# A change to a kernel

A Trainium2 kernel in Tile for eight cores. Each change is traced through the code before it is run; then its result is given, and at the end why.

## The inputs

From the reference program:

~~~python
D_MODEL = 1024
BATCH = 1
SEQ = 512
DEPTH = 1
FOX_HEADS = 8
FOX_HEAD_DIM = 64
FOX_WIDTH = FOX_HEADS * FOX_HEAD_DIM
FOX_Q_BLOCK = 128
MOBA_HEADS = 8
MOBA_HEAD_DIM = 64
MOBA_WIDTH = MOBA_HEADS * MOBA_HEAD_DIM
MOBA_BLOCK = 256
MOBA_TOPK = 3
MOBA_Q_CHUNK = 16
MLSTM_HEADS = 4
MLSTM_QK_DIM = 64
MLSTM_V_DIM = 128
MLSTM_QK_WIDTH = MLSTM_HEADS * MLSTM_QK_DIM
MLSTM_V_WIDTH = MLSTM_HEADS * MLSTM_V_DIM
MLSTM_CHUNK = 64
MLSTM_CONV = 4
N_BRANCHES = 3
BRANCH_WIDTH = 512
RMS_EPS = 1e-6
NEG = -1e30
SPLIT_SIZES = (
    FOX_WIDTH, FOX_WIDTH, FOX_WIDTH, FOX_WIDTH, FOX_HEADS,
    MOBA_WIDTH, MOBA_WIDTH, MOBA_WIDTH, MOBA_WIDTH,
    2 * MLSTM_QK_WIDTH, MLSTM_V_WIDTH, MLSTM_V_WIDTH, MLSTM_V_WIDTH,
    MLSTM_HEADS, MLSTM_HEADS,
    N_BRANCHES * D_MODEL,
)
IN_WIDTH = int(sum(SPLIT_SIZES))
SPLIT_POINTS = tuple(int(v) for v in np.cumsum(SPLIT_SIZES)[:-1])
kernel_name = "hybrid_fox_moba_mlstm_gated_parallel"
_drawn_inputs = setup_float32
def setup_float32(seed: int = 0) -> dict:
    key = jax.random.key(0)
    ks = jax.random.split(key, 12)
    f32 = jnp.float32
    x = jax.random.normal(ks[0], (BATCH, SEQ, D_MODEL), f32)
    norm_g = 1.0 + 0.02 * jax.random.normal(ks[1], (DEPTH, D_MODEL), f32)
    w_in = jax.random.normal(ks[2], (DEPTH, D_MODEL, IN_WIDTH), f32) * D_MODEL ** -0.5
    fox_b_f = (jnp.linspace(1.0, 4.0, FOX_HEADS, dtype=f32)[None, :]
               + 0.05 * jax.random.normal(ks[3], (DEPTH, FOX_HEADS), f32))
    mlstm_conv_w = jax.random.normal(ks[4], (DEPTH, MLSTM_CONV, 2 * MLSTM_QK_WIDTH), f32) * MLSTM_CONV ** -0.5
    mlstm_b_i = 0.1 * jax.random.normal(ks[5], (DEPTH, MLSTM_HEADS), f32)
    mlstm_b_f = (jnp.linspace(3.0, 6.0, MLSTM_HEADS, dtype=f32)[None, :]
                 + 0.05 * jax.random.normal(ks[6], (DEPTH, MLSTM_HEADS), f32))
    mlstm_head_g = 1.0 + 0.02 * jax.random.normal(ks[7], (DEPTH, MLSTM_V_WIDTH), f32)
    w_branch = jax.random.normal(ks[8], (DEPTH, N_BRANCHES, BRANCH_WIDTH, D_MODEL), f32) * BRANCH_WIDTH ** -0.5
    w_out = jax.random.normal(ks[9], (DEPTH, D_MODEL, D_MODEL), f32) * (0.5 * D_MODEL ** -0.5)
    final_norm_g = 1.0 + 0.02 * jax.random.normal(ks[10], (D_MODEL,), f32)
    return {"x": x, "norm_g": norm_g, "w_in": w_in, "fox_b_f": fox_b_f,
            "mlstm_conv_w": mlstm_conv_w, "mlstm_b_i": mlstm_b_i, "mlstm_b_f": mlstm_b_f,
            "mlstm_head_g": mlstm_head_g, "w_branch": w_branch, "w_out": w_out,
            "final_norm_g": final_norm_g}
def setup_float32(seed=0):
    import zlib
    import numpy as np
    out = dict(_drawn_inputs(seed))
    spreads = {}
    factors = {'norm_g': 7.118, 'mlstm_b_i': 8.0, 'mlstm_head_g': 8.0, 'final_norm_g': 2.92}
    for name, (base, spread) in spreads.items():
        noise = np.random.default_rng([zlib.crc32(name.encode()), seed]).standard_normal(out[name].shape)
        drawn = base * np.exp(spread * noise) if base else spread * noise
        out[name] = __import__('jax').numpy.asarray(drawn.astype(out[name].dtype))
    for name, factor in factors.items():
        out[name] = (out[name] * factor).astype(out[name].dtype)
    return out
def setup_inputs():
    return {k: jnp.asarray(v).astype(jnp.bfloat16) for k, v in setup_float32(0).items()}
~~~

## The kernel

This version passes the check below.

~~~python
import numpy as np
import concourse.bass as bass
from concourse import mybir
ALU = mybir.AluOpType
AF = mybir.ActivationFunctionType
ET = mybir.EngineType
BF = mybir.dt.bfloat16
F32 = mybir.dt.float32
FH = mybir.dt.float16
AX = mybir.AxisListType
NEG = -1e30
GROUP = [list(range(8))]
OFF = dict(aq=0, ak=512, av=1024, az=1536, af=2048, bq=2056, bk=2568, bv=3080, bz=3592,
           cq=4104, ck=4360, cv=4616, co=5128, cz=5640, ci=6152, cf=6156, g=6160)
def input_shard_spec():
    e = ("core_a", "core_b", "hbm")
    h = ("core_a", "core_b")
    return {
        "x": (None, e, None),
        "fox_b_f": (None, e),
        "mlstm_b_i": (None, h),
        "mlstm_b_f": (None, h),
        "mlstm_head_g": (None, e),
        "w_branch": (None, None, None, e),
    }
def _tables():
    rows = np.zeros((8, 512), np.float16)
    sel = np.zeros((8, 8), np.float32)
    k = np.arange(512, dtype=np.float32)
    for h in range(8):
        rows[h] = (2.0 ** -(h + 1.0)) * k
        sel[h, h // 2 * 2:h // 2 * 2 + 2] = 1.0
    return rows, sel
def kernel(tc, ins, outs):
    nc = tc.nc
    V, S, P, T, D = nc.vector, nc.scalar, nc.gpsimd, nc.tensor, nc.sync
    x = ins["x"][0]
    w = ins["w_in"][0]
    rows_np, sel_np = _tables()
    t_rows = nc.inline_tensor(rows_np, name="t_rows")
    t_sel = nc.inline_tensor(sel_np, name="t_sel")
    def after(inst, dep, sync=True):
        kind = mybir.DependencyClass.Sync if sync else mybir.DependencyClass.NoSync
        tc.add_manual_dep(inst.ins, dep.ins.name, mybir.DependencyInfo(kind, mybir.DependencyReason.DATA), reason="hold")
    with tc.sbuf_pool(name="sb", bufs=1) as pool, tc.psum_pool(name="ps", bufs=8) as pp, \
            tc.manual_schedule(engines={ET.PE, ET.Activation, ET.DVE, ET.SP}):
        def sb(shape, dt=BF, name=None):
            return pool.tile(shape, dt, name=name)
        def ps(shape=(128, 512), dt=F32):
            return pp.tile(list(shape), dt, name="ps", tag="ps")
        def allgather(out, src, stream):
            with tc.collective(replica_groups=GROUP, shared_outs=[out], sems=1, stream=stream) as cc:
                (recv,) = cc.sems
                send = cc.remote_dma_broadcast_einops(out, src, remote_sem=recv, repeat="R p f -> S p R f")
                cc.wait_inc(recv, send, acquire=[out])
            return send
        kF = sb([128, 512], FH, name="kF")
        qF = sb([128, 512], FH, name="qF")
        kM = sb([128, 512], FH, name="kM")
        qM = sb([128, 512], FH, name="qM")
        xs = sb([64, 1024], name="xs")
        gn8 = sb([8, 128], name="gn8")
        S.dma_start(out=xs[:], in_=x[:, :])
        S.dma_start(out=gn8[:], in_=ins["norm_g"][0].rearrange("(k p) -> k p", p=128))
        pid = D.partition_id()
        hp = pid // 2
        wv = sb([128, 8, 208], name="wv")
        def wfload(eng, n, o):
            eng.dma_start(out=wv[:, :, 192 + n * 8:200 + n * 8], in_=w[:, o:o + 8].rearrange("(k p) c -> p k c", p=128))
        wfload(S, 0, OFF["af"])
        S.preload_act_table_set("natural_log_exp_and_others")
        ones_f = sb([128, 128], F32, name="ones_f")
        V.memset(ones_f[:], 1.0)
        zero_f = sb([128, 128], F32, name="zero_f")
        V.memset(zero_f[:], 0.0)
        idf = sb([128, 128], F32, name="idf")
        tri = sb([128, 128], FH, name="tri")
        ones_h = sb([128, 128], FH, name="ones_h")
        V.memset(ones_h[:], 1.0)
        wrm = sb([128, 512], name="wrm")
        V.memset(wrm[:], 1.0)
        for t in (kM, qM, kF, qF):
            V.memset(t[64:128, :], 0.0)
        mask = sb([128, 128], name="mask")
        maskT = sb([128, 128], name="maskT")
        P.affine_select(idf[:], ones_f[:], [[1, 128]], ALU.is_equal, 0.0, base=0, channel_multiplier=-1)
        idh = sb([128, 128], FH, name="idh")
        idb = sb([128, 128], name="idb")
        P.affine_select(maskT[:], zero_f[:], [[1, 128]], ALU.is_ge, NEG, base=0, channel_multiplier=-1)
        P.affine_select(mask[:], zero_f[:], [[-1, 128]], ALU.is_ge, NEG, base=0, channel_multiplier=1)
        tri_i = P.affine_select(tri[:], ones_h[:], [[1, 128]], ALU.is_ge, 0.0, base=0, channel_multiplier=-1)
        brow = sb([128, 3], name="brow")
        for j, nm in enumerate(("fox_b_f", "mlstm_b_f", "mlstm_b_i")):
            after(P.dma_start(out=brow[:, j:j + 1], in_=ins[nm][:, :].broadcast_to([128, 1])), tri_i, False)
        ones_r = sb([1, 128], name="ones_r")
        mhalf = sb([128, 4], F32, name="mhalf")
        lnc = sb([128, 3], F32, name="lnc")
        def wload(dst, off, width):
            return D.dma_start(out=dst, in_=w[:, bass.ds(off, width)].rearrange("(k p) c -> p k c", p=128))
        for n, c in enumerate(("av", "bv", "cv")):
            wload(wv[:, :, n * 64:(n + 1) * 64], pid * 64 + OFF[c], 64)
        wfload(D, 1, OFF["ci"])
        wc = sb([128, 8, 128], name="wc")
        wload(wc[:, :, 0:64], hp * 64 + OFF["cq"], 64)
        w_hold = wload(wc[:, :, 64:128], hp * 64 + OFF["ck"], 64)
        cw = sb([4, 128], name="cw")
        cwd = ins["mlstm_conv_w"][0]
        D.dma_start(out=cw[:, 0:64], in_=cwd[:, bass.ds(hp * 64, 64)])
        D.dma_start(out=cw[:, 64:128], in_=cwd[:, bass.ds(hp * 64 + 256, 64)])
        wq = sb([128, 8, 128], name="wq")
        wload(wq[:, :, 0:64], pid * 64 + OFF["aq"], 64)
        wload(wq[:, :, 64:128], pid * 64 + OFF["bq"], 64)
        wk = sb([128, 8, 128], name="wk")
        wload(wk[:, :, 0:64], pid * 64 + OFF["ak"], 64)
        wload(wk[:, :, 64:128], pid * 64 + OFF["bk"], 64)
        D.dma_start(out=kM[64:65, :], in_=t_rows[bass.ds(pid, 1), :])
        sel = sb([128, 8], F32, name="sel")
        D.dma_start(out=sel[:], in_=t_sel[bass.ds(pid, 1), :].broadcast_to([128, 8]))
        grow = sb([1, 64], name="grow")
        D.dma_start(out=grow[:], in_=ins["mlstm_head_g"][:, :])
        wz = sb([128, 8, 256], name="wz")
        for n, c in enumerate(("co", "az", "bz", "cz")):
            wload(wz[:, :, n * 64:(n + 1) * 64], pid * 64 + OFF[c], 64)
        wg = sb([128, 3, 8, 128], name="wg")
        for n in (2, 0, 1):
            wload(wg[:, n], pid * 128 + (OFF["g"] + n * 1024), 128)
        wbr = ins["w_branch"][0]
        wbc = sb([128, 8, 128], name="wbc")
        for h in range(2):
            D.dma_start(out=wbc[h * 64:(h + 1) * 64], in_=wbr[2].rearrange("(r p) d -> p r d", p=64))
        wba = sb([128, 8, 128], name="wba")
        for n in range(2):
            D.dma_start(out=wba[n * 64:(n + 1) * 64], in_=wbr[n].rearrange("(r p) d -> p r d", p=64))
        wo = sb([128, 8, 1024], name="wo")
        wor = ins["w_out"][0].rearrange("(r p) e -> p r e", p=128)
        for q in range(4):
            D.dma_start(out=wo[:, 2 * q:2 * q + 2], in_=wor[:, 2 * q:2 * q + 2])
        xe = sb([128, 2, 256], name="xe")
        gfin = sb([128, 256], name="gfin")
        for q in range(4):
            D.dma_start(out=xe[q * 32:(q + 1) * 32], in_=x[:, q * 256:(q + 1) * 256].rearrange("(h t) e -> t h e", h=2))
            D.dma_start(out=gfin[q * 32:(q + 1) * 32],
                        in_=ins["final_norm_g"][q * 256:(q + 1) * 256].rearrange("(o e) -> o e", o=1).broadcast_to([32, 256]))
        cqs = sb([128, 515], name="cqs")
        va = sb([128, 4, 3, 65], name="va")
        warm = ps()
        for j in range(6):
            T.matmul(warm[:], wrm[:, 0:128], wrm[:], start=True, stop=True)
        gcol = sb([128, 8], F32, name="gcol")
        gcol_p = ps((128, 8), BF)
        ss1 = sb([64, 2], F32, name="ss1")
        jka = sb([64, 512], name="jka")
        jkb = sb([64, 512], name="jkb")
        S.activation(jka[:], xs[:, 0:512], AF.Square, accum_out=ss1[:, 0:1])
        V.memset(lnc[:, 1:2], float(np.log(32.0)))
        V.tensor_tensor_reduce(jkb[:], xs[:, 512:1024], xs[:, 512:1024], 1.0, 1024e-6, ALU.mult, ALU.add, accum_out=ss1[:, 1:2])
        V.tensor_copy(idh[:], idf[:])
        V.tensor_copy(idb[:], idf[:])
        V.memset(ones_r[:], 1.0)
        V.memset(mhalf[:], -0.5)
        V.memset(lnc[:, 0:1], float(np.log(2.0)))
        V.memset(lnc[:, 2:3], 1024e-6)
        ln1 = sb([64, 1], F32, name="ln1")
        rs1 = sb([64, 1], F32, name="rs1")
        S.activation(ln1[:], ss1[:, 0:1], AF.Ln, bias=ss1[:, 1:2])
        S.activation(rs1[:], ln1[:], AF.Exp, bias=lnc[0:64, 1:2], scale=-0.5)
        T.transpose(gcol_p[:], gn8[:], idb[0:8, 0:8])
        dgs = sb([64, 64], FH, name="dgs")
        V.tensor_scalar(dgs[:], idh[0:64, 0:64], rs1[:], None, ALU.mult)
        V.tensor_copy(gcol[:], gcol_p[:])
        x_p = ps((128, 8, 64))
        for k in range(8):
            T.matmul(x_p[:, k], xs[:, k * 128:(k + 1) * 128], dgs[:], start=True, stop=True)
        hT = [sb([128, 8, 4, 64], FH, name=f"hT{h}") for h in range(2)]
        for h in range(2):
            hs = sb([128, 4, 64], FH, name=f"hs{h}")
            ev = V.tensor_tensor(hs[:], x_p[:, h * 4:h * 4 + 4], gcol[:, h * 4:h * 4 + 4].unsqueeze(2).broadcast_to([128, 4, 64]), ALU.mult)
            allgather(hT[h][:].rearrange("p r k t -> p r (k t)"), hs[:].rearrange("p k t -> p (k t)"), f"h{h}")
        after(w_hold, ev)
        V.memset(qF[64:66, :], 1.0)
        V.memset(qF[64:65, :], 64.0)
        V.memset(qM[64:65, :], 1.0)
        for t in (kF, kM):
            V.memset(t[96:97, :], 64.0)
        V.memset(cqs[:, 0:3], 0.0)
        V.memset(va[:, :, :, 64:65], 2.0)
        pair4 = sb([128, 4, 32], F32, name="pair4")
        V.tensor_reduce(pair4[:, 0, :], idf[:].rearrange("p (q t) -> p t q", q=4), AX.X, ALU.add)
        for q in range(1, 4):
            V.tensor_copy(pair4[:, q, :], pair4[:, 0, :])
        def hk(k):
            return hT[k // 4][:, :, k % 4, :]
        def tok_mm(out, i, rhs, ks, stop):
            for k in ks:
                for e in range(2):
                    T.matmul(out[e * 64:(e + 1) * 64], hT[k // 4][:, 2 * i + e, k % 4, :], rhs[:, k, :], start=(k == 0),
                             stop=(stop and k == 7))
        warm2 = ps()
        for j in range(7):
            T.matmul(warm2[:], wrm[:, 0:128], wrm[:], start=True, stop=True)
        a_p = [ps((128, 208)) for i in range(4)]
        for half in range(2):
            for i in range(4):
                tok_mm(a_p[i], i, wv, range(half * 4, half * 4 + 4), True)
        fcol = sb([128, 3, 4], F32, name="fcol")
        vpid = V.partition_id()
        vhp = V.snap(vpid // 2)
        f16 = sb([128, 16, 4], F32, name="f16")
        for i in range(4):
            V.tensor_copy(f16[:, :, i], a_p[i][:, 192:208])
        for j, o in enumerate((vpid, vhp + 12, vhp + 8)):
            V.tensor_scalar(fcol[:, j:j + 1, :], f16[:, bass.ds(o, 1), :], brow[:, j:j + 1], None, ALU.add)
        fl = fcol[:, 0:2, :]
        nab = sb([128, 2, 4], F32, name="nab")
        V.scalar_tensor_tensor(nab[:], fl, -1.0, fl, ALU.mult, ALU.min)
        eab = sb([128, 2, 4], F32, name="eab")
        S.activation(eab[:], nab[:], AF.Exp)
        lab = sb([128, 2, 4], F32, name="lab")
        S.activation(lab[:], eab[:], AF.Ln, bias=1.0)
        lf = sb([128, 2, 4], F32, name="lf")
        V.scalar_tensor_tensor(lf[:], fl, 0.0, lab[:], ALU.min, ALU.subtract)
        lfh = sb([128, 2, 2, 4], FH, name="lfh")
        V.tensor_copy(lfh[:, 0], lf[:])
        V.tensor_tensor(lfh[:, 1], lf[:], lfh[:, 0], ALU.subtract)
        S.preload_act_table_set("exp_and_others")
        for i in range(4):
            S.activation(va[:, i, :, 0:64], a_p[i][:, 0:192].rearrange("p (n c) -> p n c", c=64), AF.Copy)
        cwc = sb([128, 4], F32, name="cwc")
        cw_p = ps((128, 4), BF)
        T.transpose(cw_p[:], cw[:], idb[0:4, 0:4])
        V.tensor_copy(cwc[:], cw_p[:])
        dg = sb([128, 4, 128], name="dg")
        for j in range(4):
            V.tensor_scalar(dg[:, j, :], idb[:], cwc[:, j:j + 1], None, ALU.mult)
        def proj(wt):
            q = ps()
            for k in range(8):
                T.matmul(q[:], wt[:, k, :], hk(k), start=(k == 0), stop=(k == 7))
            return q
        cq_p = proj(wc)
        S.activation(cqs[:, 3:515], cq_p[:], AF.Copy)
        c_p = ps((128, 2, 4))
        for z in range(2):
            T.matmul(c_p[:], tri[:], lfh[:, z], start=(z == 0), stop=False)
            for j in range(1, 4):
                T.matmul(c_p[:, :, j:4], ones_h[:], lfh[:, z, :, 0:4 - j], start=False, stop=(z == 1 and j == 3))
        C = sb([128, 2, 4], F32, name="C")
        V.tensor_copy(C[:], c_p[:])
        a_c = sb([128, 4], F32, name="a_c")
        V.tensor_tensor(a_c[:], fcol[:, 2, :], C[:, 1, :], ALU.subtract)
        ah = sb([128, 2, 4], FH, name="ah")
        V.tensor_copy(ah[:, 0], a_c[:])
        V.tensor_tensor(ah[:, 1], a_c[:], ah[:, 0], ALU.subtract)
        sp = sb([128, 4, 2], FH, name="sp")
        V.tensor_scalar(sp[:, :, 0], C[:, 0, :], -1.0 / 64, None, ALU.mult)
        hi64 = sb([128, 4], F32, name="hi64")
        V.tensor_scalar(hi64[:], sp[:, :, 0], 64.0, None, ALU.mult)
        V.scalar_tensor_tensor(sp[:, :, 1], C[:, 0, :], -1.0, hi64[:], ALU.mult, ALU.subtract)
        q_p = proj(wq)
        S.activation(qM[0:64, :], q_p[64:128, :], AF.Copy, scale=0.125)
        u_p = ps()
        for j in range(4):
            T.matmul(u_p[:], dg[:, j, :], cqs[:, j:j + 512], start=(j == 0), stop=(j == 3))
        ut = sb([128, 512], F32, name="ut")
        S.activation(ut[:], u_p[:], AF.Tanh, scale=0.5)
        V.tensor_scalar(qF[0:64, :], q_p[0:64, :], 0.125, None, ALU.mult)
        ab_p = ps()
        for j in range(4):
            for z in range(2):
                T.matmul(ab_p[:, j * 128:(j + 1) * 128], ah[:, z, j:j + 1].broadcast_to([128, 128]), idh[:], start=(z == 0),
                         stop=(z == 1))
        Mb = sb([128, 512], F32, name="Mb")
        V.tensor_tensor_scan(Mb[:], zero_f[:, 0:1].broadcast_to([128, 512]), ab_p[:], 0.0, ALU.add, ALU.max)
        sp_p = ps((2, 512))
        for j in range(4):
            T.matmul(sp_p[:, j * 128:(j + 1) * 128], sp[:, j, :], idh[:], start=True, stop=True)
        S.activation(kF[64:66, :], sp_p[:], AF.Copy)
        k_p = proj(wk)
        Wm = [sb([128, 512 - j * 128], name=f"Wm{j}") for j in range(4)]
        Mc = [sb([128, 128], F32, name=f"Mc{j}") for j in range(4)]
        for j in range(4):
            V.tensor_scalar(Mc[j][:], Mb[:, j * 128:(j + 1) * 128], a_c[:, j:j + 1], 0.0, ALU.subtract, ALU.max)
        qC = sb([64, 512], name="qC")
        kC = sb([64, 512], name="kC")
        V.scalar_tensor_tensor(qC[:], ut[0:64, :], 1.0, u_p[0:64, :], ALU.add, ALU.mult)
        V.scalar_tensor_tensor(kC[:], ut[64:128, :], 1.0, u_p[64:128, :], ALU.add, ALU.mult)
        Md = sb([128, 4, 128], F32, name="Md")
        mt = sb([128, 4], F32, name="mt")
        P.tensor_tensor(Md[:], Mb[:].rearrange("p (j t) -> p j t", j=4), idf[:].unsqueeze(1).broadcast_to([128, 4, 128]), ALU.mult)
        n = 64
        while n:
            P.tensor_tensor(Md[:, :, 0:n], Md[:, :, 0:n], Md[:, :, n:2 * n], ALU.add)
            n //= 2
        P.tensor_tensor(mt[:], Md[:, :, 0], C[:, 1, :], ALU.add)
        for j in range(4):
            S.activation(Wm[j][:, 0:128], Mc[j][:], AF.Exp, scale=-1.0)
            P.affine_select(Wm[j][:, 0:128], Wm[j][:, 0:128], [[1, 128]], ALU.is_ge, 0.0, base=0, channel_multiplier=-1)
            if j < 3:
                S.activation(Wm[j][:, 128:], Mb[:, (j + 1) * 128:512], AF.Exp, bias=a_c[:, j:j + 1], scale=-1.0)
            if j == 0:
                S.activation(kM[0:64, :], k_p[64:128, :], AF.Copy)
        V.tensor_copy(kF[0:64, :], k_p[0:64, :])
        AT = {}
        def s_max(n, qA, kA):
            negm = sb([128, 4], F32, name=f"negm{n}")
            for i in range(4):
                s_p = ps((128, (i + 1) * 128))
                T.matmul(s_p[:], qA[0:66, i * 128:(i + 1) * 128], kA[0:66, 0:(i + 1) * 128], start=True, stop=False)
                T.matmul(s_p[:, i * 128:(i + 1) * 128], idb[:], mask[:], start=False, stop=True)
                V.tensor_reduce(negm[:, i:i + 1], s_p[:], AX.X, ALU.max, negate=True)
            negh = sb([128, 4], FH, name=f"negh{n}")
            V.tensor_scalar(negh[:], negm[:], 1.0 / 64, None, ALU.mult)
            AT[n] = negh
        def m_row(n, qA):
            m_p = ps((1, 512))
            for i in range(4):
                T.matmul(m_p[:, i * 128:(i + 1) * 128], AT[n][:, i:i + 1], idh[:], start=True, stop=True)
            S.activation(qA[96:97, :], m_p[:], AF.Copy)
        pT = {n: sb([128, 4, 512], name=f"pT{n}") for n in range(2)}
        def s_exp(n, qA, kA):
            for j in range(4):
                s_p = ps((128, 512 - j * 128))
                T.matmul(s_p[:], kA[0:97, j * 128:(j + 1) * 128], qA[0:97, j * 128:512], start=True, stop=False)
                T.matmul(s_p[:, 0:128], idb[:], maskT[:], start=False, stop=True)
                S.activation(pT[n][:, j, j * 128:512], s_p[:], AF.Exp)
        thz = sb([128, 4, 256], F32, name="thz")
        sz = sb([128, 4, 3, 64], name="sz")
        zc = sb([128, 4, 192], name="zc")
        def zo(i):
            z_p = ps((128, 256))
            tok_mm(z_p, i, wz, range(8), True)
            S.activation(thz[:, i, :], z_p[:], AF.Tanh, scale=0.5)
            S.activation(zc[:, i, :], z_p[:, 64:256], AF.Copy)
            szi = sz[:, i].rearrange("p n c -> p (n c)")
            P.tensor_tensor(szi, thz[:, i, 64:256], zc[:, i, :], ALU.mult)
            P.tensor_tensor(szi, szi, zc[:, i, :], ALU.add)
        zo(0)
        s_max(1, qM, kM)
        s_max(0, qF, kF)
        zo(1)
        GW = sb([128, 4, 512], name="GW")
        for j in range(4):
            g_p = ps((128, 512 - j * 128))
            T.matmul(g_p[:], kC[:, j * 128:(j + 1) * 128], qC[:, j * 128:512], start=True, stop=True)
            V.scalar_tensor_tensor(GW[:, j, j * 128:512], g_p[:], 1.0 / 32, Wm[j][:], ALU.mult, ALU.mult)
        m_row(1, qM)
        zo(2)
        m_row(0, qF)
        em2 = sb([128, 4], F32, name="em2")
        S.activation(em2[:], mt[:], AF.Exp, bias=lnc[:, 0:1], scale=-1.0)
        zo(3)
        th1 = sb([128, 4, 64], F32, name="th1")
        S.activation(th1[:], thz[:, :, 0:64], AF.Copy, bias=1.0)
        o_p = ps((128, 4, 65))
        for i in range(4):
            for j in range(i + 1):
                T.matmul(o_p[:, i, :], GW[:, j, i * 128:(i + 1) * 128], va[:, j, 2, :], start=(j == 0), stop=(j == i))
        s_exp(1, qM, kM)
        s_exp(0, qF, kF)
        gb = sb([128, 64], name="gb")
        gr_p = ps((128, 64))
        T.matmul(gr_p[:], ones_r[:], grow[:], start=True, stop=True)
        S.activation(gb[:], gr_p[:], AF.Copy)
        P.tensor_tensor(sz[:, :, 2, :], sz[:, :, 2, :], gb[:].unsqueeze(1).broadcast_to([128, 4, 64]), ALU.mult)
        dn = sb([128, 4], F32, name="dn")
        V.scalar_tensor_tensor(dn[:], o_p[:, :, 64], -1.0, em2[:], ALU.mult, ALU.max)
        V.tensor_tensor(dn[:], o_p[:, :, 64], dn[:], ALU.max)
        V.reciprocal(dn[:], dn[:])
        hc = sb([128, 4, 64], F32, name="hc")
        ss2 = sb([128, 4], F32, name="ss2")
        hsq = sb([128, 64], name="hsq")
        for i in range(4):
            V.scalar_tensor_tensor(hc[:, i], o_p[:, i, 0:64], dn[:, i:i + 1], th1[:, i], ALU.mult, ALU.mult)
        for i in range(4):
            V.tensor_tensor_reduce(hsq[:], hc[:, i], hc[:, i], 1.0, 0.0, ALU.mult, ALU.add, accum_out=ss2[:, i:i + 1])
        ssa = sb([128, 8, 4], F32, name="ssa")
        allgather(ssa[:], ss2[:], "s")
        gt = sb([128, 3, 2, 8, 32], name="gt")
        gp = {}
        def gates_a(n):
            gp[n] = ps()
            for k in range(4):
                T.matmul(gp[n][:], wg[:, n, k, :], hk(k), start=(k == 0), stop=False)
        def gates_b(n):
            for k in range(4, 8):
                T.matmul(gp[n][:], wg[:, n, k, :], hk(k), start=False, stop=(k == 7))
            S.activation(gt[:, n], gp[n][:].rearrange("p (b h t) -> p h b t", h=2, t=32), AF.Tanh, scale=0.5)
        yab = sb([128, 4, 2, 64], name="yab")
        yabT = [sb([128, 256], name=f"yabT{h}") for h in range(2)]
        yab_all = [sb([128, 8, 256], name=f"yab_all{h}") for h in range(2)]
        yc = sb([128, 2, 2, 64], name="yc")
        ycT = sb([128, 256], name="ycT")
        yc_all = sb([128, 8, 256], name="yc_all")
        def pv(n):
            oo = ps((128, 4, 65))
            for i in range(4):
                for j in range(i + 1):
                    T.matmul(oo[:, i, :], pT[n][:, j, i * 128:(i + 1) * 128], va[:, j, n, :], start=(j == 0), stop=(j == i))
            rc = sb([128, 4], F32, name=f"rc{n}")
            V.reciprocal(rc[:], oo[:, :, 64])
            for i in range(4):
                V.scalar_tensor_tensor(yab[:, i, n, :], oo[:, i, 0:64], rc[:, i:i + 1], sz[:, i, n, :], ALU.mult, ALU.mult)
        pv(1)
        gates_a(2)
        pv(0)
        gates_b(2)
        ssm = sb([128, 4], F32, name="ssm")
        ssx = sb([128, 4, 8], F32, name="ssx")
        V.tensor_tensor(ssx[:], ssa[:].rearrange("p r f -> p f r"), sel[:].unsqueeze(1).broadcast_to([128, 4, 8]), ALU.mult)
        V.tensor_reduce(ssm[:], ssx[:], AX.X, ALU.add)
        V.tensor_scalar(ssm[:], ssm[:], 4.0 / 128, 4e-6, ALU.mult, ALU.add)
        P.tensor_tensor(ssm[:], ssm[:], mhalf[:], ALU.pow)
        yp = ps((128, 512), BF)
        for i in range(4):
            T.transpose(yp[:, i * 128:(i + 1) * 128], yab[:, i].rearrange("p n c -> p (n c)"), idb[:])
        for h in range(2):
            V.tensor_copy(yabT[h][:].rearrange("p (b t) -> p b t", t=32), yp[:].rearrange("p (b h t) -> p h b t", h=2, t=32)[:, h])
        allgather(yab_all[0][:], yabT[0][:], "y0")
        allgather(yab_all[1][:], yabT[1][:], "y1")
        gates_a(0)
        for i in range(4):
            V.scalar_tensor_tensor(yc[:, i % 2, i // 2, :], hc[:, i], ssm[:, i:i + 1], sz[:, i, 2, :], ALU.mult, ALU.mult)
        gates_b(0)
        ycp = ps((128, 256), BF)
        for ii in range(2):
            T.transpose(ycp[:, ii * 128:(ii + 1) * 128], yc[:, ii].rearrange("p q c -> p (q c)"), idb[:])
        V.tensor_copy(ycT[:].rearrange("p (h b t) -> p h b t", h=2, t=32), ycp[:].rearrange("p (b h t) -> p h b t", h=2, t=32))
        allgather(yc_all[:], ycT[:], "yc")
        gates_a(1)
        gates_b(1)
        S.preload_act_table_set("natural_log_exp_and_others")
        mrec = {}
        def branch_ab(h):
            bb = [ps((128, 256)) for n in range(2)]
            for r in range(8):
                for n in range(2):
                    hs_ = slice(n * 64, (n + 1) * 64)
                    T.matmul(bb[n][:], wba[hs_, r, :], yab_all[h][hs_, r, :], start=(r == 0), stop=(r == 7))
            tt = [sb([128, 256], F32, name=f"tt{h}{n}") for n in range(2)]
            for n in range(2):
                V.scalar_tensor_tensor(tt[n][:], gt[:, n, h].rearrange("p b t -> p (b t)"), 1.0, bb[n][:], ALU.add, ALU.mult)
            V.tensor_tensor(tt[0][:], tt[0][:], tt[1][:], ALU.add)
            return tt[0]
        mc = sb([128, 2, 8, 32], F32, name="mc")
        tsum = [branch_ab(h) for h in range(2)]
        bc = [ps((128, 256)) for q in range(2)]
        for r in range(8):
            for q in range(2):
                hs_ = slice(q * 64, (q + 1) * 64)
                T.matmul(bc[q][:], wbc[hs_, r, :], yc_all[hs_, r, :], start=(r == 0), stop=(r == 7))
        for q in range(2):
            bs = slice(q * 4, (q + 1) * 4)
            V.scalar_tensor_tensor(mc[:, :, bs, :], gt[:, 2, :, bs, :], 1.0,
                                   bc[q][:].rearrange("p (h b t) -> p h b t", h=2, t=32), ALU.add, ALU.mult)
        for h in range(2):
            mg = sb([128, 256], name=f"mg{h}")
            V.tensor_tensor(mg[:], tsum[h][:], mc[:, h].rearrange("p b t -> p (b t)"), ALU.add)
            mr = sb([128, 8, 32], name=f"mrec{h}")
            with tc.collective(replica_groups=GROUP, shared_outs=[mr[:]], sems=1, stream=f"m{h}") as cc:
                (recv,) = cc.sems
                inc = cc.remote_dma_broadcast_einops(mr[:], mg[:].rearrange("p (s f) -> p s f", s=8), remote_sem=recv,
                                                     rearrange="R P S F -> S P R F")
                cc.wait_inc(recv, inc, acquire=[mr[:]])
            mrec[h] = mr
        vall = [sb([128, 8, 256], name=f"vall{h}") for h in range(2)]
        ov = outs[0][0].rearrange("(r h t) (q e) -> h q t r e", h=2, t=32, q=4)
        def out_mm(h):
            fo = ps((128, 256))
            for r in range(8):
                for q in range(4):
                    T.matmul(fo[q * 32:(q + 1) * 32, :], mrec[h][:, r, :], wo[:, r, q * 256:(q + 1) * 256], start=(r == 0),
                             stop=(r == 7), tile_position=(0, q * 32))
            return fo
        def out_res(h, fo):
            vf = sb([128, 256], F32, name=f"vf{h}")
            vg = sb([128, 256], name=f"vg{h}")
            vsq = sb([128, 256], name=f"vsq{h}")
            ss3 = sb([128, 1], F32, name=f"ss3{h}")
            V.scalar_tensor_tensor(vf[:], fo[:], 0.5, xe[:, h, :], ALU.mult, ALU.add)
            S.activation(vsq[:], vf[:], AF.Square, accum_out=ss3[:])
            V.tensor_tensor(vg[:], vf[:], gfin[:], ALU.mult)
            return ss3, vg
        def out_norm(h, ss3, vg):
            ss_p = ps((128, 1))
            T.matmul(ss_p[:], pair4[:].rearrange("p q t -> p (q t)"), ss3[:], start=True, stop=True)
            ln3 = sb([128, 1], F32, name=f"ln3{h}")
            rs3 = sb([128, 1], F32, name=f"rs3{h}")
            S.activation(ln3[:], ss_p[:], AF.Ln, bias=lnc[:, 2:3])
            S.activation(rs3[:], ln3[:], AF.Exp, bias=lnc[:, 1:2], scale=-0.5)
            vo = sb([128, 256], name=f"vo{h}")
            V.tensor_scalar(vo[:], vg[:], rs3[:], None, ALU.mult)
            allgather(vall[h][:], vo[:], f"v{h}")
        fo0 = out_mm(0)
        fo1 = out_mm(1)
        n0 = out_res(0, fo0)
        n1 = out_res(1, fo1)
        out_norm(0, *n0)
        out_norm(1, *n1)
        for h in range(2):
            for q in range(4):
                (D if q % 2 == 0 else S).dma_start(out=ov[h][q], in_=vall[h][q * 32:(q + 1) * 32])
~~~

## The check

Each version is built for the chip and then run in the instruction-level simulator with its race detector on. The run must end, and the outputs must be finite and agree with the reference within bounds. A version can fail by a data race, a semaphore race, a deadlock, NaN or inf, wrong values, a read of memory that it has not written, or a refusal by the build. The simulator fills memory that was never written with NaN and refuses most reads of bytes that still belong to an earlier tile. Tile gives a tile its slot at its first write; tiles of one tag take their slots in the order in which the code first writes them, while other ready work may be reordered; a deadlock over slots is found when the kernel is built. The race detector takes semaphore waits and drains, with what follows from them, as order. Queue order serves between TensorE's matmuls and transposes, except in the row-tile case below; on another engine it does not order a compute instruction's write after an earlier compute instruction's read, whatever the distance. It also counts as data races, when nothing orders them, two engines on one PSUM bank and 32-partition quadrant, reads included; two matmuls from different row tiles of one tiling mode into one bank and quadrant; and two Pool instructions in which different Q7 cores both read or both write the same 16 partitions, the cores being counted from each operand's start partition. A wait on an engine's compute instruction covers its earlier compute instructions. Most reads of SBUF or PSUM bytes last written under another tensor's name are refused, padding included.

## Change 1, to the kernel above

~~~diff
--- before.py
+++ after.py
@@ -1,6 +1,7 @@
 import numpy as np
 import concourse.bass as bass
 from concourse import mybir
+from concourse.libnrt import PhysicalAddress, get_dma_mask_from_physical, logical_to_physical_core_id
 ALU = mybir.AluOpType
 AF = mybir.ActivationFunctionType
 ET = mybir.EngineType
@@ -58,6 +59,20 @@
         qF = sb([128, 512], FH, name="qF")
         kM = sb([128, 512], FH, name="kM")
         qM = sb([128, 512], FH, name="qM")
+        def gather(out, src, stream):
+            with tc.collective(replica_groups=GROUP, shared_outs=[out[:]], sems=1, stream=stream) as cc:
+                (recv,) = cc.sems
+                for arm in tc.SwitchCoreId([ET.Pool], n=128):
+                    rank = arm.logical % 8
+                    chip = arm.logical - rank
+                    def addr(r):
+                        return PhysicalAddress.from_phys(logical_to_physical_core_id(chip + r))
+                    def route(r):
+                        return get_dma_mask_from_physical(addr(r).phys, addr(0).phys)
+                    to = addr(0)
+                    cc.remote_dma(out[:, rank], src[:], remote_sem=recv, pid=to.pnc, routing_id=to.rid, dma_engine_mask=route(rank))
+                    if rank == 0:
+                        cc.wait_inc(recv, sum(route(r).bit_count() for r in range(8)), acquire=[out[:]])
         xs = sb([64, 1024], name="xs")
         gn8 = sb([8, 128], name="gn8")
         S.dma_start(out=xs[:], in_=x[:, :])
@@ -489,7 +504,7 @@
             S.activation(rs3[:], ln3[:], AF.Exp, bias=lnc[:, 1:2], scale=-0.5)
             vo = sb([128, 256], name=f"vo{h}")
             V.tensor_scalar(vo[:], vg[:], rs3[:], None, ALU.mult)
-            allgather(vall[h][:], vo[:], f"v{h}")
+            gather(vall[h], vo, f"v{h}")
         fo0 = out_mm(0)
         fo1 = out_mm(1)
         n0 = out_res(0, fo0)
~~~

### Trace

1. The diff, hunk by hunk.
 - Import hunk: `PhysicalAddress`, `get_dma_mask_from_physical` and `logical_to_physical_core_id` come from `concourse.libnrt`. No buffer is touched.
 - Helper hunk: `gather(out, src, stream)` opens a collective with one semaphore `recv`, a Pool switch of 128 arms, one `cc.remote_dma` per arm, and one `cc.wait_inc` in the arms with `rank == 0`.
 - Call hunk: in `out_norm`, `allgather(vall[h][:], vo[:], f"v{h}")` becomes `gather(vall[h], vo, f"v{h}")`. It touches `vall0`, `vall1`, `vo0`, `vo1` and the streams `v0` and `v1`. No PSUM bank, pool tag or tile size changes.

2. Names and build-time values. `gather` is defined before `vall` exists, but it receives tiles as arguments and uses only `tc`, `GROUP`, `ET` and the imports. `arm.logical % 8` for logical 0 gives rank 0, chip 0. Logical 3 gives rank 3, chip 0. Logical 7 gives rank 7, chip 0. Logical 127 gives rank 7, chip 120. `addr(0)` is therefore the first core of the arm's own group of eight. `to.pnc`, `to.rid` and the mask come from functions whose bodies are left out. Nothing printed makes them wrong.

3. Shapes. `vall[h]` is `[128, 8, 256]`, so `out[:, rank]` is `[128, 256]`: 128 partitions with 256 bf16 values each, 512 bytes at byte offset `rank * 512`. `src[:]` is `vo`, `[128, 256]` bf16. Source and destination agree in shape and dtype, so no cast is asked for. For rank 0 the offset is 0, for rank 4 it is 2048, and for rank 7 it is 3584, ending at 4096, which is the row size. Nothing runs out of bounds, and the eight blocks are disjoint, so the senders do not overwrite each other on rank 0.

4. Are the operands legal for the issuing engine? The switch is on `ET.Pool`, so the copies are issued from Pool. Both `vo` and `vall` are SBUF, and neither is PSUM, which Pool and DMA cannot reach. The Trainium skill's page on debugging hangs warns of crossbar transposes in flight with remote writes. The transposes in this kernel are `T.transpose` on TensorE, not DMA transposes, so that condition is not met.

5. Does the send read a finished `vo`? It is written by `V.tensor_scalar(vo[:], vg[:], rs3[:], None, ALU.mult)` on Vector and read by a Pool remote DMA in the switch. Tile tracks the write-then-read across engines, and the name `vo{h}` is written once per half. Nothing later overwrites `vo0` or `vo1`, since the pool gives each name its own tile. This leaves no write-after-read hazard on the source.

6. Semaphore on rank 0. Each of the eight cores sends one DMA per half to rank 0's `recv`, with mask `route(r)`. The wait is for `sum(route(r).bit_count() for r in range(8))`. The Trainium skill's page on DMA says that each participating engine's last descriptor is a strongly ordered +1, and that only the full count proves that all data landed. If every set bit posts one increment, the total equals the sum: a uniform mask of m bits gives 8m on both sides. The wait needs the whole sum, so no proper subset of the eight senders can satisfy it. How `remote_dma` counts increments per mask is left out, so a mismatch cannot be shown from the printed lines. Each half opens its own collective and its own stream, so the increments of `v0` are not meant for the wait of `v1`.

7. Could the other ranks hang? In the arms of ranks 1 to 7 there is no `cc.wait_inc`, because `if rank == 0:` guards it. They send and fall through. Their own `recv` gets no data increment, since every `to` is `addr(0)`, and nothing waits on it. Rank 0 also sends to itself, so the sum over `range(8)` has eight contributors. No cycle is visible. Readiness signalling inside `tc.collective` is left out.

8. Who writes `vall` on each core before it is read? The removed `allgather` used a broadcast with `repeat="R p f -> S p R f"`, and its `cc.wait_inc(recv, send, acquire=[out])` ran on every core. So the old code filled all eight blocks of `vall[h]` on all eight cores. The new code has one destination:
 - Core 0: blocks 0 to 7 written by ranks 0 to 7, then acquired.
 - Core 3: sends its block to core 0, and its own `vall0` receives nothing.
 - Core 7: likewise, nothing lands in its `vall0` or `vall1`.

9. Are there other writers of `vall` on cores 1 to 7? The tile is created by `vall = [sb([128, 8, 256], name=f"vall{h}") for h in range(2)]`. There is no memset, no local copy and no other DMA into it. `cc.remote_dma(out[:, rank], ...)` names the local handle, but its bytes go to `addr(0)`. So 128 x 4096 bytes per half stay unwritten on seven cores.

10. Does every core read `vall`? The last loop is unchanged: `(D if q % 2 == 0 else S).dma_start(out=ov[h][q], in_=vall[h][q * 32:(q + 1) * 32])`. It has no rank test. First trip h=0, q=0: Sync reads partitions 0 to 31 of `vall0`. Middle trip h=0, q=3: Scalar's queue reads partitions 96 to 127. Last trip h=1, q=3: the same partitions of `vall1`. All eight DMAs run on all eight cores. On core 0 they follow the acquired wait. On cores 1 to 7 they copy bytes nobody wrote.

11. What would those bytes be? The pool has `bufs=1`, and each `vall{h}` is a separate name without a shared tag, so no earlier tile's data is indicated there. The check fills never-written memory with NaN. Cores 1 to 7 therefore copy NaN into their `outs[0]`, over the whole output. Because the tile is claimed through `shared_outs=[out[:]]` in a build common to all cores, the build has no evident reason to object to the read.

12. Could those outputs be ignored? `outs[0]` is written in full by each core in the passing code, and no printed line says which core's copy is compared. If only core 0's copy counts, and a DMA moving NaN elsewhere is not itself reported, the version is right. Core 0 gets exactly what it got before, in the same block order, and `ov` with `r` on axis 1 of `vall` still matches `out[:, rank]`. The printed rule that outputs must be finite, and that a read of unwritten memory fails, points the other way.

13. Other race candidates. On core 0 the remote writes into `vall` are ordered before the output DMAs by the full-count wait and the `acquire`. On cores 1 to 7 no write to `vall` exists, so no unordered pair of accesses arises. No PSUM access and no row-tile matmul is altered.

14. Weighing. The certain fact is that seven cores store a `vall` that no one fills, on every schedule. By the stated fill rule it shows as NaN in their outputs, more directly than as a refused read of another tile's bytes. The unprinted mask accounting is only a possible fault. The remaining doubt is whether the copies of cores 1 to 7 are examined. The forecast is NaN in the output.

Verdict before the run: it produces NaN or inf (chance of passing: 36 in 100).

### Result

The version read memory that it had not written, or went out of bounds.

~~~text
concourse.bass_interp.WorkerFailure: Worker process crashed during simulation: 2 (exit code 1), 3 (exit code 1), 4 (exit code 1), 5 (exit code 1), 6 (exit code 1), 7 (exit code 1), 8 (exit code 1)
Worker 2 raised RuntimeError: Attempt to read data for sbuf tensor vall0_912 (id: 122) accessed memory that's uninitialized
(The other workers' errors are in this exception's `raised`, and on stderr.)
~~~

## Why change 1 failed

Another version passed the same check. Against the failing version:

~~~diff
--- before.py
+++ after.py
@@ -198,7 +198,10 @@
         for t in (kF, kM):
             V.memset(t[96:97, :], 64.0)
         V.memset(cqs[:, 0:3], 0.0)
-        V.memset(va[:, :, :, 64:65], 2.0)
+        late = V.memset(va[:, :, :, 64:65], 2.0)
+        vall = [sb([128, 8, 256], name=f"vall{h}") for h in range(2)]
+        for h in range(2):
+            after(P.memset(vall[h][:].rearrange("p r e -> p (r e)").bitcast(F32), 0.0), late)
         pair4 = sb([128, 4, 32], F32, name="pair4")
         V.tensor_reduce(pair4[:, 0, :], idf[:].rearrange("p (q t) -> p t q", q=4), AX.X, ALU.add)
         for q in range(1, 4):
@@ -477,7 +480,6 @@
                                                      rearrange="R P S F -> S P R F")
                 cc.wait_inc(recv, inc, acquire=[mr[:]])
             mrec[h] = mr
-        vall = [sb([128, 8, 256], name=f"vall{h}") for h in range(2)]
         ov = outs[0][0].rearrange("(r h t) (q e) -> h q t r e", h=2, t=32, q=4)
         def out_mm(h):
             fo = ps((128, 256))
~~~

The message says that workers 2 to 8 crashed and prints worker 2's error, a read of `vall0` bytes never written. Those workers are likely the seven cores with ranks 1 to 7.

In `gather` every arm sends to one core: `to = addr(0)`, then `cc.remote_dma(out[:, rank], src[:], ...)`. Rank 0 receives all eight blocks of 512 bytes per partition, 4096 in all. On the other seven cores nothing writes `vall0` or `vall1`. The output loop is not guarded by rank, so each of them issues `dma_start(out=ov[h][q], in_=vall[h][q * 32:(q + 1) * 32])` and is refused at `vall0`.

A wait cannot help. `cc.wait_inc` only declares a count, and the join pads the other arms up to rank 0's, so the read proceeds with no data behind it. In the passing kernel the push broadcast filled `vall` on every core.

The repair creates `vall` early and zeroes both tiles with `P.memset`. That makes the read legal but gives ranks 1 to 7 no data: they store zeros, and rank 0's blocks are overwritten as before. It silences the check.

The deciding rule, that most unwritten reads are refused, is the checker's. By the code a chip would store leftover SBUF bytes on those seven cores while rank 0's result stays complete. Since the zero version passes, only the checker objects; a chip was not run.

The trace in hindsight. The cause was right, but the forecast form was wrong: NaN in an output was predicted, while the simulator refused the read itself. Steps 8 to 10 decided it.

Step 11 is false: "Cores 1 to 7 therefore copy NaN into their `outs[0]`"; the read of `vall0` raised the error, so nothing was copied. Step 14 repeats it: "more directly than as a refused read". Step 7 is false: "nothing waits on it"; the output reads after the join wait for the largest total, to which the join pads the arms of ranks 1 to 7.

Step 12's doubt is settled by the passing version, whose zeros on seven cores are accepted. Steps 2 and 6 rested on left-out helpers; the passing version keeps the same mask sum and ends.

To carry over. When a broadcast to all cores is replaced by a gather to one, check whether the other cores still read the destination tile. Nothing else may have written it there, and the simulator refuses most such reads before any NaN reaches an output.
